# A change to a kernel

A Trainium2 kernel in Tile. Each change is traced through the code before it is run; then its result is given, and at the end why.

## The inputs

From the reference program:

~~~python
D_MODEL = 1024
BATCH = 1
SEQ = 1024
DEPTH = 1
CHUNK = 64
HEAD_DIM = 64
MIX_WIDTH = D_MODEL
A_HEADS = (MIX_WIDTH // 2) // HEAD_DIM
A_KV_HEADS = 2
A_GROUP = A_HEADS // A_KV_HEADS
A_WINDOW = 128
A_BAND_CHUNKS = -(-A_WINDOW // CHUNK) + 1
B_HEADS = (MIX_WIDTH - A_HEADS * HEAD_DIM) // HEAD_DIM
B_LEFT_CHUNKS = 8
B_BAND_CHUNKS = B_LEFT_CHUNKS + 1
B_MAX_REL = 128
D_FF = 4 * D_MODEL
EPS = 1e-6
NEG_INF = -1e30
QA_W = A_HEADS * HEAD_DIM
KA_W = A_KV_HEADS * HEAD_DIM
QB_W = B_HEADS * HEAD_DIM
PROJ_W = QA_W + 2 * KA_W + 3 * QB_W
kernel_name = "hybrid_swa_sink_chunk_relpos_block"
_drawn_inputs = setup_inputs
def setup_inputs(seed: int = 0) -> dict:
    key = jax.random.key(seed)
    ks = jax.random.split(key, 13)
    f32 = jnp.float32
    def nrm(k, shape, scale):
        return jax.random.normal(k, shape, f32) * scale
    return {
        "x": nrm(ks[0], (BATCH, SEQ, D_MODEL), 1.0),
        "norm1_g": 1.0 + nrm(ks[1], (DEPTH, D_MODEL), 0.02),
        "w_in": nrm(ks[2], (DEPTH, D_MODEL, PROJ_W), D_MODEL ** -0.5),
        "sinks_a": nrm(ks[3], (DEPTH, A_HEADS), 0.5),
        "rel_bias_b": nrm(ks[4], (DEPTH, B_HEADS, 2 * B_MAX_REL + 1), 0.1),
        "out_norm_a_g": 1.0 + nrm(ks[5], (DEPTH, QA_W), 0.02),
        "out_norm_b_g": 1.0 + nrm(ks[6], (DEPTH, QB_W), 0.02),
        "w_out": nrm(ks[7], (DEPTH, MIX_WIDTH, D_MODEL), MIX_WIDTH ** -0.5),
        "norm2_g": 1.0 + nrm(ks[8], (DEPTH, D_MODEL), 0.02),
        "w_ff1": nrm(ks[9], (DEPTH, D_MODEL, D_FF), D_MODEL ** -0.5),
        "w_ff2": nrm(ks[10], (DEPTH, D_FF, D_MODEL), D_FF ** -0.5),
        "final_norm_g": 1.0 + nrm(ks[11], (D_MODEL,), 0.02),
    }
def setup_inputs(seed=0):
    import zlib
    import numpy as np
    out = dict(_drawn_inputs(seed))
    spreads = {}
    factors = {'out_norm_a_g': 5.267, 'out_norm_b_g': 5.081, 'norm2_g': 3.961, 'final_norm_g': 2.823}
    for name, (base, spread) in spreads.items():
        noise = np.random.default_rng([zlib.crc32(name.encode()), seed]).standard_normal(out[name].shape)
        drawn = base * np.exp(spread * noise) if base else spread * noise
        out[name] = __import__('jax').numpy.asarray(drawn.astype(out[name].dtype))
    for name, factor in factors.items():
        out[name] = (out[name] * factor).astype(out[name].dtype)
    return out
~~~

## The kernel

This version passes the check below.

~~~python
from contextlib import ExitStack
import concourse.bass as bass
import concourse.tile as tile
from concourse import mybir
from concourse._compat import with_exitstack
from concourse.masks import make_identity
F32 = mybir.dt.float32
F32R = mybir.dt.float32r
AF = mybir.ActivationFunctionType
ALU = mybir.AluOpType
PSUM = bass.MemoryType.PSUM
DRAM = bass.MemoryType.DRAM
P = 128
SEQ = 1024
D = 1024
NK = D // P
TB = SEQ // P
HALF = 512
DFF = 4096
NQ = DFF // (4 * P)
HD = 64
EPS = 1e-6
NEG = -1e30
BIG = 3e38
QA0, KA0, VA0, QB0, KB0, VB0 = 0, 512, 640, 768, 1280, 1792
NPAGES = 35
GQ = 2
AHEAD1 = 2
AT_ONCE = 3
AHEAD2 = 2
LOAD2 = 3
LOOK_AHEAD = 2
START_FILL = 3
A_FILL = 7
B_FILL = (11, 14)
LAST_FILL = ((12, 9), (12, 10))
NEXT_AT = {(4, 2): (1, 2), (6, 4): (1, 1, 2, 2), (10, 4): (1, 3, 4, 7)}
POOL_NORM = ((1, 0), (1, 1))
@with_exitstack
def kernel_body(
    ctx: ExitStack,
    tc: tile.TileContext,
    x: bass.AP,
    xT: bass.AP,
    norm1_g: bass.AP,
    w_in: bass.AP,
    sinks: bass.AP,
    relb: bass.AP,
    dist: bass.AP,
    og: bass.AP,
    w_out: bass.AP,
    norm2_g: bass.AP,
    w_ff1: bass.AP,
    w_ff2: bass.AP,
    final_g: bass.AP,
    out: bass.AP,
):
    nc = tc.nc
    cp = ctx.enter_context(tc.tile_pool(name="cp", bufs=1))
    main = ctx.enter_context(tc.tile_pool(name="main", bufs=1))
    cv = ctx.enter_context(tc.tile_pool(name="cv", bufs=1))
    small = ctx.enter_context(tc.tile_pool(name="small", bufs=4))
    dp = ctx.enter_context(tc.tile_pool(name="dp", bufs=1, space=DRAM))
    def f(ap):
        return ap.bitcast(F32)
    def page(shape, name, dt=F32R):
        return main.tile(shape, dt, tag="pg", bufs=NPAGES, name=name)
    def stage(shape, name, dt=F32):
        return main.tile(shape, dt, tag="ws", bufs=3, name=name)
    ident = cp.tile([P, P], F32, name="ident")
    make_identity(nc, ident)
    ones = cv.tile([P, 1], F32, name="ones")
    nc.vector.memset(ones, 1.0)
    eps4 = cv.tile([P, 1], F32, name="eps4")
    nc.vector.memset(eps4, EPS / 4)
    nsink = cv.tile([P, 8], F32, name="nsink")
    psink = cv.tile([P, 8], F32, name="psink")
    ogc = cv.tile([P, 8], F32, name="ogc")
    g1c = cv.tile([P, 8], F32, name="g1c")
    nc.scalar.dma_start(g1c, norm1_g)
    warm = cv.tile([P, 1], F32, name="warm")
    nc.scalar.activation(warm, eps4, AF.Sqrt)
    small.tile([P, 120], F32, tag="pad", bufs=1, name="pad")
    last_load = [None]
    def load(dst, src, mark=False):
        ins = nc.sync.dma_start(dst, src)
        if last_load[0] is not None:
            dep = mybir.DependencyInfo(mybir.DependencyClass.NoSync, mybir.DependencyReason.DATA)
            tc.add_manual_dep(ins.ins, last_load[0], dep, reason="program order")
        if mark:
            last_load[0] = ins.ins.name
    pe_order = {"on": False, "last": None}
    def pe(ins):
        if pe_order["on"]:
            if pe_order["last"] is not None:
                dep = mybir.DependencyInfo(mybir.DependencyClass.NoSync, mybir.DependencyReason.DATA)
                tc.add_manual_dep(ins.ins, pe_order["last"], dep, reason="program order")
            pe_order["last"] = ins.ins.name
    def matmul(*args, **kw):
        pe(nc.tensor.matmul(*args, **kw))
    def transpose(*args):
        pe(nc.tensor.transpose(*args))
    def split_l(engine, lo, full, hi):
        engine.tensor_tensor(lo, full, f(hi), ALU.subtract)
    def rstd(ss, n, width, name, r=None):
        if r is None:
            r = small.tile([P, width], F32, tag=f"rs{width}", name=f"r_{name}")
        u = small.tile([P, width], F32, tag=f"ru{width}", bufs=2, name=f"u_{name}")
        w = small.tile([P, width], F32, tag=f"rw{width}", bufs=2, name=f"w_{name}")
        q = small.tile([P, width], F32, tag=f"rq{width}", bufs=2, name=f"q_{name}")
        nc.scalar.activation(u, ss, AF.Sqrt, bias=eps4, scale=1.0 / (4 * n))
        nc.vector.tensor_scalar(w, ss, 1.0 / (4 * n), EPS / 4, ALU.mult, ALU.add)
        nc.vector.reciprocal(q, u)
        if width == 1:
            nc.vector.tensor_scalar(w, w, q, u, ALU.mult, ALU.add)
        else:
            nc.vector.tensor_tensor(w, w, q, ALU.mult)
            nc.vector.tensor_tensor(w, w, u, ALU.add)
        nc.vector.reciprocal(r, w)
        return r
    def mm3(ps, a, b, start, stop, shared=False):
        matmul(ps, a[0], b[0], start=start, stop=False, skip_group_check=shared)
        matmul(ps, a[0], b[1], start=False, stop=False, skip_group_check=shared)
        matmul(ps, a[1], b[0], start=False, stop=stop, skip_group_check=shared)
    def load_weight(src, shape, name, low_engine, cuts=1, pieces=1):
        st = stage(shape, f"st_{name}")
        w = [page(shape, f"w{hl}_{name}") for hl in range(2)]
        def steps():
            n = shape[1] // cuts
            for i in range(0, shape[1], n):
                load(st[:, i : i + n], src[:, i : i + n])
                for j in range(i, i + n, n // pieces):
                    c = slice(j, j + n // pieces)
                    nc.scalar.activation(w[0][:, c], st[:, c], AF.Copy)
                    split_l(low_engine, w[1][:, c], st[:, c], w[0][:, c])
                yield
        if cuts > 1:
            return w, steps()
        for _ in steps():
            pass
        return w
    def dram(shape, name):
        return dp.tile(shape, F32, tag=name, name=name)
    yd = dram([8, P, 2, 2, HALF], "yd")
    hB = [dram([P, 2, D], f"hB{n}") for n in range(TB // 2)]
    ud = [[dram([P, 2, HALF], f"ud{n}_{p}") for p in range(1, 8)] for n in range(NQ)]
    ap_ = ExitStack()
    sp_ = ExitStack()
    sp = sp_.enter_context(tc.tile_pool(name="sp", bufs=1))
    sps = sp_.enter_context(tc.tile_pool(name="sps", bufs=1, space=PSUM))
    r1 = cv.tile([P, TB], F32, name="r1")
    R1 = page([P, SEQ], "R1", F32)
    xT_src = xT.rearrange("(k p) s -> p k s", p=P)
    nT = [[[page([P, 2, HALF], f"nT{t}{hl}{g}") for g in range(4)] for hl in range(2)] for t in range(2)]
    xs = {}
    def load_xT(t, k):
        if k % 2 == 0:
            xs[t] = sp.tile([P, 2, HALF], F32, tag="xs", bufs=6, name=f"xs{t}{k // 2}")
        src = xs[t][:, k % 2]
        nc.sync.dma_start(src, xT_src[:, k, t * HALF : (t + 1) * HALF])
        gain = g1c[:, k : k + 1]
        hi, lo = (nT[t][hl][k // 2][:, k % 2] for hl in range(2))
        nc.scalar.activation(hi, src, AF.Copy, scale=gain)
        nc.vector.scalar_tensor_tensor(lo, src, gain, f(hi), ALU.mult, ALU.subtract)
    def token_scales(t):
        ss = small.tile([P, 4], F32, tag="ss4", name=f"ss1_{t}")
        for b in range(4):
            tb = 4 * t + b
            xr = sp.tile([P, D], F32, tag="xr", bufs=4, name=f"xr{tb}")
            load(xr, x[tb * P : (tb + 1) * P, :], True)
            nc.scalar.activation(xr, xr, AF.Square, accum_out=ss[:, b : b + 1])
        rstd(ss, D, 4, f"n1_{t}", r1[:, 4 * t : 4 * t + 4])
    def scales_along(t):
        tp = sps.tile([P, HALF], F32, tag="r", bufs=2, name=f"r1_{t}")
        for b in range(4):
            transpose(tp[:, b * P : (b + 1) * P], r1[:, 4 * t + b : 4 * t + b + 1].to_broadcast([P, P]), ident)
        nc.scalar.activation(R1[:, t * HALF : (t + 1) * HALF], tp, AF.Copy)
    def project(acc, w, t, ks=range(NK)):
        for k in ks:
            n = [nT[t][hl][k // 2][:, k % 2, :] for hl in range(2)]
            mm3(acc, (w[0][:, k], w[1][:, k]), n, k == 0, k == NK - 1)
    def place(acc, kind, name, dst, t, low_engine):
        if name == "vA":
            st = page([P, 2, HALF], f"ts_{name}_{t}")
        else:
            st = main.tile([P, 2, HALF], F32R, tag="tst", bufs=2, name=f"ts_{name}_{t}")
        c = slice(t * HALF, (t + 1) * HALF)
        if kind == "v":
            nc.vector.tensor_tensor(f(st[:, 0]), acc, R1[:, c], ALU.mult)
            return lambda *where: turn_v(st, name, dst, t, *where)
        if kind[0] == "q":
            nc.vector.scalar_tensor_tensor(f(st[:, 1]), acc, HD**-0.5, R1[:, c], ALU.mult, ALU.mult)
        else:
            nc.vector.tensor_tensor(f(st[:, 1]), acc, R1[:, c], ALU.mult)
        nc.scalar.activation(st[:, 0], f(st[:, 1]), AF.Copy)
        split_l(low_engine, st[:, 1], f(st[:, 1]), st[:, 0])
        for hl in range(2):
            for s in range(2):
                src = f(st[s * HD : (s + 1) * HD, hl])
                if kind == "q":
                    nc.sync.dma_start(f(dst[s][hl * HD : (hl + 1) * HD, c]), src)
                else:
                    for rep in range(2):
                        nc.sync.dma_start(f(dst[2 * hl + s][rep * HD : (rep + 1) * HD, c]), src)
    def turn_v(st, name, dst, t, psum, tag, bufs):
        tp = psum.tile([P, 4, 2, HD], F32, tag=tag, bufs=bufs, name=f"vt_{name}_{t}")
        for b in range(4):
            transpose(tp[:, b].rearrange("p a c -> p (a c)"), f(st[:, 0, b * P : (b + 1) * P]), ident)
        hi = dst[t][:, :, :, :HD]
        nc.scalar.activation(hi, tp, AF.Copy)
        split_l(nc.vector, dst[t][:, :, :, HD:], tp, hi)
    def proj_weight(c0, name, low_engine, *cuts):
        return load_weight(w_in[:, c0 : c0 + P].rearrange("(k p) c -> p k c", p=P), [P, NK, P], name, low_engine, *cuts)
    def new_q(name):
        return [page([P, SEQ], f"Q{name}{s}") for s in range(2)]
    def new_k(name):
        return [page([P, SEQ], f"K{name}{s}") for s in range(4)]
    def new_v(name):
        return [page([P, 4, 2, 2 * HD], f"V{name}{t}") for t in range(2)]
    def in_proj(c0, kind, name, dst, new):
        w = proj_weight(c0, name, nc.gpsimd)
        yield
        later = None
        for t in range(2):
            acc = aps.tile([P, HALF], F32, tag="w", bufs=3, name=f"ip_{name}_{t}")
            for k in range(NK):
                project(acc, w, t, (k,))
                if k == 2 and later:
                    later(aps, "w", 3)
                if k == NK - 1:
                    if t == 0:
                        dst.extend(new(name))
                    later = place(acc, kind, name, dst, t, nc.gpsimd)
                yield
        if later:
            yield
            yield
            later(aps, "w", 3)
    dve, pool = nc.vector, nc.gpsimd
    KA, VA, Q = new_k("A"), new_v("A"), new_q("A0")
    first = [("k", KA0, "kA", KA), ("q", QA0, "qA0", Q), ("v", VA0, "vA", VA)]
    def load_steps(plan):
        for work in plan:
            if isinstance(work, int):
                load_xT(0, work)
            else:
                next(work)
    pe_order["on"] = True
    wk, k_steps = proj_weight(KA0, "kA", dve, 4)
    wq, q_steps = proj_weight(QA0, "qA0", dve, 4)
    load_steps([0, k_steps, 1, q_steps, 2, k_steps, 3, q_steps, 4, k_steps, 5, q_steps, 6, k_steps, 7, q_steps])
    wts = [wk, wq, proj_weight(VA0, "vA", pool)]
    token_scales(0)
    for k in range(NK):
        load_xT(1, k)
    token_scales(1)
    load(psink, sinks.partition_broadcast(P))
    load(ogc, og)
    def first_acc(n, t):
        return sps.tile([P, HALF], F32, tag=f"ip{n}{t}", bufs=1, name=f"ip_{first[n][2]}_{t}")
    def first_place(n, t, acc):
        kind, _, name, dst = first[n]
        return place(acc, kind, name, dst, t, nc.vector)
    accs = [first_acc(n, 0) for n in range(3)]
    for n, ks in [(n, (k, k + 1)) for k in range(0, NK, 2) for n in range(2)] + [(2, range(NK))]:
        project(accs[n], wts[n], 0, ks)
    accs0, accs = accs, [first_acc(n, 1) for n in range(3)]
    project(accs[0], wts[0], 1, (0, 1))
    scales_along(0)
    turns = [first_place(n, 0, accs0[n]) for n in range(3)]
    project(accs[0], wts[0], 1, range(2, NK))
    project(accs[1], wts[1], 1)
    Qs = [Q, [], [], []]
    ahead_A1 = in_proj(QA0 + P, "q", "qA1", Qs[1], new_q)
    next(ahead_A1)
    project(accs[2], wts[2], 1, (0, 1))
    turns[2](sps, "r", 2)
    project(accs[2], wts[2], 1, (2, 3))
    scales_along(1)
    first_place(0, 1, accs[0])
    first_place(1, 1, accs[1])
    project(accs[2], wts[2], 1, range(4, NK))
    turn_last = first_place(2, 1, accs[2])
    sp_.close()
    aps = ap_.enter_context(tc.tile_pool(name="aps", bufs=1, space=PSUM, reuse_waits="tile"))
    at = ap_.enter_context(tc.tile_pool(name="at", bufs=1, reuse_waits="tile"))
    padF = [at.tile([P, 2, 2 * P], F32R, name=f"padF{i}") for i in range(1)]
    padL = [at.tile([P, 2, 2 * P], F32R, name=f"padL{i}") for i in range(2)]
    for T in padF:
        nc.gpsimd.memset(f(T[:, :, P:]), 0.0)
    for T in padL:
        nc.gpsimd.memset(f(T[:, :, :P]), 0.0)
    pad_count = [0, 0]
    def window(kind, i):
        nb = min(i, 1 if kind == "A" else 4) + 1
        return i - nb + 1, nb * P
    def scores(kind, i, Q, K, S):
        k0, n = window(kind, i)
        if n > 512:
            parts = [(S[:, 0, :320], 0, 320), (S[:, 1, :320], 320, 320)]
        else:
            w = max(n, 2 * P)
            parts = [(S[:, 0, :w], 0, w)]
        for hl in range(2):
            for dst, o, w in parts:
                matmul(
                    dst, Q[:, i * P : (i + 1) * P], K[hl][:, k0 * P + o : k0 * P + o + w],
                    start=hl == 0, stop=hl == 1,
                )
    def exponentials(kind, i, bias, init, S, pr, nm, sm):
        k0, n = window(kind, i)
        w = (2 if kind == "A" else 5) * P
        bs = bias[:, w - n : w]
        if n > 512:
            v = lambda a: a.rearrange("p (a b) -> p a b", a=2)
            nc.vector.tensor_tensor_reduce(v(pr[:, :n]), S[:, :, :320], v(bs), -1.0, init, ALU.add, ALU.min, nm)
        else:
            nc.vector.tensor_tensor_reduce(pr[:, :n], S[:, 0, :n], bs, -1.0, init, ALU.add, ALU.min, nm)
        nc.scalar.activation(pr[:, :n], pr[:, :n], AF.Exp, bias=nm, scale=-1.0, accum_out=sm)
        return k0, n, pr
    def stats(name):
        return [small.tile([P, 4], F32, tag=t, name=f"{t}_{name}") for t in ("nm", "sm", "rc")]
    def split_transposed(tp, T, lo, hi):
        nc.scalar.activation(T[:, 0, lo:hi], tp, AF.Copy)
        split_l(nc.vector, T[:, 1, lo:hi], tp, T[:, 0, lo:hi])
    sq = {}
    class Pair:
        def __init__(self, kind, j, Q, K, V, y=None):
            self.kind, self.j, self.Q, self.K, self.V, self.y = kind, j, Q, K, V, y
            self.m = j if kind == "A" else 4 + j
            self.bias, self.out = [], {}
        def biases(self):
            if self.bias:
                return self.bias
            for s in range(2):
                h = 2 * self.j + s
                b = at.tile([P, 5 * P], F32, tag="bias", bufs=2, name=f"b_{self.kind}{h}")
                if self.kind == "A":
                    far = b[:, 2 * P : 4 * P]
                    nc.sync.dma_start(far, dist)
                    nc.gpsimd.tensor_scalar(b[:, : 2 * P], far, 2.0 ** -(h + 1), None, ALU.mult)
                else:
                    nc.sync.dma_start(b, relb[h])
                    nc.gpsimd.memset(b[:HD, 5 * P - HD :], NEG)
                    nc.gpsimd.memset(b[HD:, :HD], NEG)
                self.bias.append(b)
            return self.bias
        def rows(self, t):
            if t not in self.out:
                self.out[t] = (
                    at.tile([P, HALF], F32, tag="Y", bufs=2, name=f"Y{self.m}_{t}"),
                    at.tile([P, HALF], F32, tag="yc", bufs=1, name=f"yc{self.m}_{t}"),
                )
            return self.out[t]
        def finish(self, t):
            Y, yc = self.out[t]
            c = slice(t * HALF, (t + 1) * HALF)
            if self.j == 0 and t == 0:
                sq[self.kind] = page([P, SEQ], f"sq{self.kind}", F32)
            acc = sq[self.kind][:, c]
            if self.j == 0:
                nc.gpsimd.tensor_tensor(acc, Y, Y, ALU.mult)
            elif self.m == 7 and t == 1:
                nc.scalar.activation(yc, Y, AF.Square)
                nc.vector.tensor_tensor(acc, acc, yc, ALU.add)
            else:
                y2 = page([P, HALF], f"y2{t}_{self.m}", F32)
                nc.gpsimd.tensor_tensor(y2, Y, Y, ALU.mult)
                nc.gpsimd.tensor_tensor(acc, acc, y2, ALU.add)
            if self.y is None:
                y = page([P, 2, HALF], f"y{t}_{self.m}")
                split_y(y, Y, self.m)
                nc.sync.dma_start(yd[self.m, :, t], f(y))
            else:
                split_y(self.y[t], Y, self.m)
    class UnitA:
        def __init__(self, pair, i0):
            self.pair, self.i0, self.name = pair, i0, f"A{pair.j}_{i0}"
            self.first = [lambda s=s: self.score(s) for s in range(2)]
            self.second = [lambda: self.turn(0), lambda: self.turn(1), lambda: self.apply(0), lambda: self.apply(1)]
            self.P = {}
            self.T = {}
            self.banks = [[x for x in ((i0 - 1, (0,)), (i0 + 1, (1,))) if x[0] >= 0], [(i0, (0, 1))]]
        def score(self, s):
            p, j = self.pair, self.pair.j
            if s == 0:
                self.nm, self.sm, self.rc = stats(self.name)
                self.S = aps.tile([P, 2, 2, 2 * P], F32, tag="S", bufs=2, name=f"S_{self.name}")
            pt = at.tile([P, 5 * P], F32, tag="P", bufs=6, name=f"P_{self.name}_{s}")
            h = 2 * j + s
            for b in range(2):
                scores("A", self.i0 + b, p.Q[s], p.K[j // 2 :: 2], self.S[:, s, b : b + 1])
            for b in range(2):
                c = slice(2 * s + b, 2 * s + b + 1)
                self.P[b, s] = exponentials(
                    "A", self.i0 + b, p.biases()[s], nsink[:, h : h + 1],
                    self.S[:, s, b : b + 1], pt[:, b * 2 * P : (b + 1) * 2 * P], self.nm[:, c], self.sm[:, c],
                )
            if s == 0:
                return
            es = self.S[:, 0, 0, :4]
            for s in range(2):
                c = slice(2 * s, 2 * s + 2)
                nc.scalar.activation(es[:, c], self.nm[:, c], AF.Exp, bias=psink[:, 2 * j + s : 2 * j + s + 1])
            nc.vector.tensor_tensor(self.sm, self.sm, es, ALU.add)
            nc.vector.reciprocal(self.rc, self.sm)
            for (b, s), (k0, n, q) in self.P.items():
                engine = nc.gpsimd if (b, s) in POOL_NORM else nc.vector
                engine.tensor_scalar(q[:, :n], q[:, :n], self.rc[:, 2 * s + b : 2 * s + b + 1], None, ALU.mult)
        def turn(self, u):
            tp = aps.tile([P, HALF], F32, tag="w", bufs=3, name=f"pt_{self.name}_{u}")
            T = self.T[u] = at.tile([P, 2, HALF], F32R, tag="PT", bufs=3, name=f"T_{self.name}_{u}")
            col = 0
            for kb, qs in self.banks[u]:
                for b in qs:
                    for s in range(2):
                        k0, _, q = self.P[b, s]
                        transpose(tp[:, col : col + P], q[:, (kb - k0) * P : (kb - k0 + 1) * P], ident)
                        col += P
            split_transposed(tp[:, :col], T, 0, col)
        def apply(self, u):
            p = self.pair
            if u == 0:
                self.av = aps.tile([P, 2, 2, P], F32, tag="av", bufs=1, name=f"av_{self.name}")
            av = self.av.rearrange("p a b c -> p (a b c)")
            col = 0
            for n, (kb, qs) in enumerate(self.banks[u]):
                w = 2 * P * len(qs)
                for hl in range(2):
                    matmul(
                        av[:, qs[0] * 2 * P : qs[0] * 2 * P + w], p.V[kb // 4][:, kb % 4, p.j // 2],
                        self.T[u][:, hl, col : col + w],
                        start=u == 0 and n == 0 and hl == 0, stop=u == 1 and hl == 1, skip_group_check=True,
                    )
                col += w
            if u == 0:
                return
            ym, yc = p.rows(self.i0 // 4)
            c = slice(self.i0 % 4 * P, (self.i0 % 4 + 2) * P)
            v = lambda a: a.rearrange("p (a b) -> p a b", a=2)
            for s in range(2):
                row = slice(s * HD, (s + 1) * HD)
                nc.scalar.activation(v(yc[row, c]), self.av[HD:, :, s, :], AF.Copy)
                nc.vector.tensor_tensor(v(ym[row, c]), self.av[:HD, :, s, :], v(yc[row, c]), ALU.add)
            if self.i0 % 4 == 2:
                p.finish(self.i0 // 4)
    class UnitB:
        def __init__(self, pair, s, t):
            self.pair, self.s, self.t, self.h = pair, s, t, 2 * pair.j + s
            self.i0, self.name = 4 * t, f"B{self.h}_{t}"
            self.kbs = list(range(max(0, self.i0 - 4), self.i0 + 4))
            self.first = [lambda b=b: self.score(b) for b in range(4)]
            self.second = [lambda n=n: self.step(n) for n in range(len(self.kbs) + 2)]
            self.P = {}
            self.T = {}
        def score(self, b):
            p, h = self.pair, self.h
            if b == 0:
                self.nm, self.sm, self.rc = stats(self.name)
            c = slice(b, b + 1)
            S = aps.tile([P, 2, 512], F32, tag="S", bufs=2, name=f"S_{self.name}_{b}")
            pt = at.tile([P, 5 * P], F32, tag="P", bufs=6, name=f"P_{self.name}_{b}")
            scores("B", self.i0 + b, p.Q[self.s], p.K[self.s :: 2], S)
            k0, n, q = self.P[self.i0 + b] = exponentials(
                "B", self.i0 + b, p.biases()[self.s], BIG, S, pt, self.nm[:, c], self.sm[:, c],
            )
            nc.vector.reciprocal(self.rc[:, c], self.sm[:, c])
            nc.vector.tensor_scalar(q[:, :n], q[:, :n], self.rc[:, c], None, ALU.mult)
        def step(self, n):
            if n < len(self.kbs):
                self.turn(self.kbs[n])
            if n > 1:
                self.apply(self.kbs[n - 2])
        def span(self, kb):
            return range(max(kb, self.i0), min(kb + 4, self.i0 + 3) + 1)
        def turn(self, kb):
            qs = self.span(kb)
            w = len(qs) * P
            tp = aps.tile([P, HALF], F32, tag="w", bufs=3, name=f"pt_{self.name}_{kb}")
            for n, i in enumerate(qs):
                k0, _, q = self.P[i]
                transpose(tp[:, n * P : (n + 1) * P], q[:, (kb - k0) * P : (kb - k0 + 1) * P], ident)
            c0 = (qs[0] - self.i0) * P
            if w == P:
                front = c0 == 0
                pads = padF if front else padL
                T = pads[pad_count[front] % len(pads)]
                pad_count[front] += 1
                lo = 0 if front else P
                c0 -= lo
                split_transposed(tp[:, :w], T, lo, lo + P)
                w = 2 * P
            else:
                T = at.tile([P, 2, HALF], F32R, tag="PT", bufs=3, name=f"T_{self.name}_{kb}")
                split_transposed(tp[:, :w], T, 0, w)
            self.T[kb] = (T, c0, w)
        def apply(self, kb):
            p = self.pair
            first, last = kb == self.kbs[0], kb == self.kbs[-1]
            if first:
                self.av = aps.tile([P, HALF], F32, tag="av", bufs=1, name=f"av_{self.name}")
            T, c0, w = self.T[kb]
            for hl in range(2):
                matmul(
                    self.av[:, c0 : c0 + w], p.V[kb // 4][:, kb % 4, self.s], T[:, hl, :w],
                    start=first and hl == 0, stop=last and hl == 1, skip_group_check=True,
                )
            if not last:
                return
            ym, yc = p.rows(self.t)
            row = slice(self.s * HD, (self.s + 1) * HD)
            nc.scalar.activation(ym[row], self.av[:HD], AF.Copy)
            nc.scalar.activation(yc[row], self.av[HD:], AF.Copy)
            if self.s:
                engine = nc.vector if p.m == 7 and self.t == 1 else nc.gpsimd
                engine.tensor_tensor(ym, ym, yc, ALU.add)
                p.finish(self.t)
    def split_y(y, src, m):
        gain = ogc[:, m : m + 1]
        nc.scalar.activation(y[:, 0], src, AF.Copy, scale=gain)
        nc.vector.scalar_tensor_tensor(y[:, 1], src, gain, f(y[:, 0]), ALU.mult, ALU.subtract)
    def new_y(m):
        return [page([P, 2, HALF], f"y{t}_{m}") for t in range(2)]
    def group_rstd(kind, psum, tag, bufs, r):
        ps = psum.tile([P, TB], F32, tag=tag, bufs=bufs, name=f"ss_{kind}")
        for tb in range(TB):
            matmul(ps[:, tb : tb + 1], sq[kind][:, tb * P : (tb + 1) * P], ones, start=True, stop=True)
        return rstd(ps, HALF, TB, f"g{kind}", r)
    nc.vector.tensor_scalar(nsink, psink, -1.0, None, ALU.mult)
    def load_y(m):
        y = new_y(m)
        for t in range(2):
            nc.sync.dma_start(f(y[t]), yd[m, :, t])
        return y
    def out_weight(m):
        return load_weight(w_out[m * P : (m + 1) * P, :], [P, D], f"o{m}", pool, 1, 2)
    hres = {}
    def out_proj_step(ps, ys, ws, q, tb, c):
        y = ys[q][tb // 4][:, :, tb % 4 * P : (tb % 4 + 1) * P]
        mm3(ps, (y[:, 0], y[:, 1]), [v[:, c] for v in ws[q]], q == 0, q == 3)
    class Filler:
        def __init__(self):
            self.queue = []
            self.due = 0.0
        def add(self, name, work, started=False):
            self.queue.append([name, work, started])
        def ready(self, n):
            for item in self.queue[:n]:
                if not item[2]:
                    next(item[1])
                    item[2] = True
        def step(self):
            while self.queue:
                self.ready(2)
                try:
                    next(self.queue[0][1])
                    return
                except StopIteration:
                    self.queue.pop(0)
        def steps(self, n):
            self.due += n
            while self.due >= 1:
                self.due -= 1
                self.step()
        def finish(self, name):
            while any(q[0] == name for q in self.queue):
                self.step()
    def interleave(unit, nexts, n_fill):
        rows = len(unit.second)
        at_row = NEXT_AT.get((rows, len(nexts)), [n * rows // len(nexts) for n in range(len(nexts))])
        done = 0
        for r, work in enumerate(unit.second):
            work()
            while done < len(nexts) and at_row[done] <= r:
                nexts[done]()
                done += 1
            fill.steps(n_fill / rows)
    def out_proj_a():
        ys, ws = [], []
        for m in range(4):
            ys.append(load_y(m))
            ws.append(out_weight(m))
        yield
        for tb in range(TB):
            h = hres[tb] = page([P, D], f"h{tb}", F32)
            nc.sync.dma_start(h, x[tb * P : (tb + 1) * P, :])
            for dh in range(2):
                c = slice(dh * HALF, (dh + 1) * HALF)
                ps = aps.tile([P, HALF], F32, tag="w", bufs=3, name=f"op_A_{tb}_{dh}")
                for q in range(4):
                    out_proj_step(ps, ys, ws, q, tb, c)
                    if q == 3:
                        nc.vector.scalar_tensor_tensor(h[:, c], ps, rA[:, tb : tb + 1], h[:, c], ALU.mult, ALU.add)
                    yield
    fill = Filler()
    units = []
    fill.add("A1", ahead_A1, True)
    for j in range(4):
        if j > 1:
            fill.add(f"A{j}", in_proj(QA0 + j * P, "q", f"qA{j}", Qs[j], new_q))
        pair = Pair("A", j, Qs[j], KA, VA)
        units += [(UnitA(pair, i0), f"A{j}", A_FILL) for i0 in range(0, TB, 2)]
    y7 = new_y(7)
    for j in range(4):
        Q, K, V = [], [], []
        fill.add(f"B{j}", in_proj(KB0 + j * P, "k", f"kB{j}", K, new_k))
        fill.add(f"B{j}", in_proj(QB0 + j * P, "q", f"qB{j}", Q, new_q))
        fill.add(f"B{j}", in_proj(VB0 + j * P, "v", f"vB{j}", V, new_v))
        pair = Pair("B", j, Q, K, V, y7 if j == 3 else None)
        units += [(UnitB(pair, s, t), f"B{j}", B_FILL[t] if j < 3 else LAST_FILL[t][s]) for t in range(2) for s in range(2)]
    fill.add("out", out_proj_a())
    ahead = []
    def look_ahead(n):
        while len(ahead) < n and todo:
            unit, name, _ = todo.pop(0)
            fill.finish(name)
            ahead.append(unit)
            yield from unit.first
    todo = list(units)
    ys, ws = [], []
    for n, piece in enumerate(look_ahead(LOOK_AHEAD)):
        piece()
        fill.steps(START_FILL)
        if n == 1:
            turn_last(aps, "w", 3)
    for unit, name, n_fill in units:
        if unit.name == "B2_0":
            rA = group_rstd("A", aps, "w", 3, None)
        ahead.remove(unit)
        if unit is units[-1][0]:
            for m in (4, 5, 6):
                ys.append(load_y(m))
                ws.append(out_weight(m))
        interleave(unit, list(look_ahead(LOOK_AHEAD if unit.name[0] == "A" else 1)), n_fill)
    fill.finish("out")
    rB = small.tile([P, TB], F32, tag="rB", bufs=1, name="rB")
    for m in (7,):
        ys.append(load_y(m) if m < 7 else y7)
        ws.append(out_weight(m))
    ap_.close()
    mp_ = ExitStack()
    mp = mp_.enter_context(tc.tile_pool(name="mp", bufs=1, reuse_waits="tile"))
    mps = mp_.enter_context(tc.tile_pool(name="mps", bufs=1, space=PSUM, reuse_waits="tile"))
    def flat(t):
        return t.rearrange("p a b -> p (a b)")
    def page2(shape, name, dt=F32):
        return mp.tile(shape, dt, tag="pg2", bufs=10, name=name)
    def tst(shape, name):
        return main.tile(shape, F32, tag="tst", bufs=2, name=name)
    def pair_psum(name):
        return mps.tile([P, 2, HALF], F32, tag="ab", bufs=3, name=name)
    g2b = mp.tile([P, D], F32, tag="gb", name="g2b")
    nc.sync.dma_start(g2b, norm2_g.partition_broadcast(P))
    opb = {}
    def out_proj_b(tb, qs):
        if 0 in qs:
            opb[tb] = pair_psum(f"op_B_{tb}")
        for q in qs:
            for dh in range(2):
                out_proj_step(opb[tb][:, dh], ys, ws, q, tb, slice(dh * HALF, (dh + 1) * HALF))
            turn()
    rows = {}
    def rows2(tb, meanwhile=()):
        h = hres.pop(tb)
        ps = flat(opb.pop(tb))
        nc.vector.scalar_tensor_tensor(ps, ps, rB[:, tb : tb + 1], h, ALU.mult, ALU.add)
        ss = small.tile([P, 1], F32, tag="ss", name=f"ss2_{tb}")
        nc.scalar.activation(h, ps, AF.Square, accum_out=ss)
        for work in meanwhile:
            work()
        r = rstd(ss, D, 1, f"n2_{tb}")
        nc.scalar.activation(h, ps, AF.Copy)
        nc.sync.dma_start(hB[tb // 2][:, tb % 2], h)
        if tb % 4 < 2:
            rows[tb] = main.tile([P, 2, HALF], F32, tag="tst", bufs=2, name=f"n2_{tb}")
        else:
            rows[tb] = page([P, 2, HALF], f"n2_{tb}", F32)
        nc.vector.scalar_tensor_tensor(flat(rows[tb]), ps, r, g2b, ALU.mult, ALU.mult)
    X, F, S = {}, {}, {}
    turns = []
    def turn():
        if turns:
            for work in turns.pop(0):
                work()
    def part(n):
        return slice(n * 2 * P, (n + 1) * 2 * P)
    def turned(half, d, n, g):
        tp = mps.tile([P, 2, 2 * P], F32, tag="tp", bufs=2, name=f"tp_{half}{d}_{n}{g}")
        for k in range(2):
            for b in range(2):
                src = rows[4 * half + 2 * n + b][:, d]
                transpose(tp[:, k, b * P : (b + 1) * P], src[:, (2 * g + k) * P : (2 * g + k + 1) * P], ident)
        return tp
    def operand(p, n, g, src, engine):
        if p not in X:
            X[p] = [[page([P, 2, HALF], f"X{p}{hl}{i}") for i in range(2)] for hl in range(2)]
        hi, lo = (X[p][hl][g][:, :, part(n)] for hl in range(2))
        nc.scalar.activation(hi, src, AF.Copy)
        split_l(engine, lo, src, hi)
    def first_half(d, n, g):
        if (d, g) not in F:
            F[d, g] = page2([P, 2, HALF], f"F{d}{g}")
        full = F[d, g][:, :, part(n)]
        nc.scalar.activation(full, turned(0, d, n, g), AF.Copy)
        operand(1 + d, n, g, full, pool)
    held = {}
    def second_half(n, g):
        if g not in S:
            F[2, g] = page([P, 2, HALF], f"F2{g}", F32)
            S[g] = page2([P, 2, HALF], f"S3_{g}", F32)
        a11, _, a22 = (F[d, g][:, :, part(n)] for d in range(3))
        nc.scalar.activation(a22, turned(1, 1, n, g), AF.Copy)
        tp = held[n, g] = turned(1, 0, n, g)
        dve.tensor_tensor(S[g][:, :, part(n)], a11, tp, ALU.subtract)
        dve.tensor_tensor(tp, tp, a22, ALU.add)
    def replace(p, n):
        for g in range(2):
            tp = held[n, g]
            a11, a12, _ = (F[d, g][:, :, part(n)] for d in range(3))
            if p == 6:
                dve.tensor_tensor(tp, tp, a11, ALU.subtract)
            else:
                dve.tensor_tensor(tp, a12, tp, ALU.subtract)
    def banked(p, n):
        for g in range(2):
            operand(p, n, g, held[n, g], dve)
    def combined(p, n):
        for g in range(2):
            operand(p, n, g, (F[2, g] if p == 4 else S[g])[:, :, part(n)], dve)
    def steps(*works):
        turns.append([lambda f=f, a=a: f(*a) for f, *a in works])
    chores = {(0, 5): ((7, 0), (7, 1)), (0, 6): ((4, 0), (4, 1))}
    w1s = {}
    def load1(n, blocks=((0, 0), (0, 1), (1, 0), (1, 1))):
        if n < NQ:
            for kh, j in blocks:
                src = w_ff1[kh * HALF : (kh + 1) * HALF, n * HALF + j * 2 * P : n * HALF + (j + 1) * 2 * P]
                w1s[n, kh, j] = (page1 if j else stage)([P, 4, 2 * P], f"w1_{n}_{kh}{j}")
                load(w1s[n, kh, j], src.rearrange("(k p) c -> p k c", p=P))
    def page1(shape, name, dt=F32):
        return page(shape, name, dt)
    def sum_of(a, b, op, name, engine, alloc):
        t = alloc(name)
        engine.tensor_tensor(t, a, b, op)
        return t
    def second_operands(src, made, p, name, engine, alloc):
        if p == 1:
            return src(0, 0)
        if p == 2:
            return src(1, 0)
        if p == 3:
            return src(1, 1)
        a, b = {
            5: lambda: (src(0, 1), src(0, 0)),
            6: lambda: (src(1, 1), made[5]),
            7: lambda: (src(1, 1), src(0, 1)),
            4: lambda: (src(1, 0), made[6]),
        }[p]()
        made[p] = sum_of(a, b, ALU.subtract, name, engine, alloc)
        return made[p]
    def split(full, name, engine, alloc):
        w = [alloc(f"{name}{hl}", hl) for hl in range(2)]
        nc.scalar.activation(w[0], full, AF.Copy)
        split_l(engine, w[1], full, w[0])
        return w
    wops, wsum = {}, {}
    def prepare1(n, p, at):
        if n >= NQ or (n, p) in wops:
            return
        made = wsum.setdefault(n, {})
        second = page2 if at < 2 or at > 4 else page1
        t = second_operands(
            lambda i, j: w1s[n, i, j], made, p, f"T{n}_{p}", dve, lambda name: second([P, 4, 2 * P], name)
        )
        wops[n, p] = split(t, f"W{n}_{p}", pool, lambda name, hl: (second if hl else page1)([P, 4, 2 * P], name, F32R))
    chains = {}
    def product1(n, p):
        a, c = chains.setdefault(n, [None, None])
        if p in (1, 5, 2):
            ps = pair_psum(f"f1_{n}_{p}")
            if p == 1:
                chains[n][0] = ps
            if p == 5:
                chains[n][1] = ps
        else:
            ps = c if p == 3 else a
        hi, lo = wops.pop((n, p))
        for u in range(2):
            cols = slice(u * P, (u + 1) * P)
            for k in range(4):
                x2 = [X[p][hl][k // 2][:, k % 2] for hl in range(2)]
                mm3(ps[:, u], (hi[:, k, cols], lo[:, k, cols]), x2, k == 0 and p in (1, 5, 2), k == 3, True)
                if k % 2:
                    turn()
        kept = saved.setdefault(n, {})
        ps = flat(ps)
        if p in (1, 5, 6):
            if p == 5 and n:
                kept[p] = tst([P, 2 * HALF], f"k{n}_{p}")
            else:
                kept[p] = page2([P, 2 * HALF], f"k{n}_{p}")
            nc.scalar.activation(kept[p], ps, AF.Copy)
            return
        v = tst([P, 2 * HALF], f"v{n}") if p == 4 else kept[{3: 6, 7: 5, 2: 1}[p]]
        if p == 7 or (n, p) == (0, 2):
            dve.tensor_tensor(v, ps, v, ALU.add)
            dve.scalar_tensor_tensor(v, v, 0.0, v, ALU.max, ALU.mult)
        else:
            if p != 4:
                dve.tensor_tensor(ps, ps, v, ALU.add)
            nc.scalar.activation(v, ps, AF.Relu)
            dve.tensor_tensor(v, ps, v, ALU.mult)
        if p != 4:
            put(n, {3: 2, 7: 4, 2: 1}[p], v)
            return
        u00, u01, u11, u10 = kept[1], kept[6], kept[5], v
        dve.tensor_tensor(u11, u10, u11, ALU.add)
        put(n, 5, u11)
        dve.tensor_tensor(u10, u00, u10, ALU.subtract)
        put(n, 7, u10)
        dve.tensor_tensor(u00, u11, u00, ALU.subtract)
        put(n, 6, u00)
        dve.tensor_tensor(u01, u01, u00, ALU.subtract)
        put(n, 3, u01)
    def put(n, p, v):
        nc.sync.dma_start(flat(ud[n][p - 1]), v)
    saved = {}
    order1 = [(0, 1), (0, 2), (1, 1)] + [(0, p) for p in (5, 6, 3, 7)] + [(1, 5), (0, 4)]
    order1 += [(1, p) for p in (6, 3, 7, 2, 4)]
    order1 += [(n, p) for n in range(2, NQ) for p in (1, 5, 6, 3, 7, 2, 4)]
    out_proj_b(0, range(3))
    out_proj_b(1, range(3))
    group_rstd("B", mps, "tp", 2, rB)
    out_proj_b(0, (3,))
    out_proj_b(1, (3,))
    rows2(0)
    rows2(1)
    load1(0)
    for tb in range(2, TB):
        if tb in (3, 5):
            for d in range(2):
                for g in range(2):
                    steps((first_half, d, tb // 4, g))
        if tb == 7:
            steps((second_half, 0, 0))
            steps()
            steps((second_half, 0, 1))
            steps((banked, 5, 0))
        out_proj_b(tb, range(4))
        rows2(tb, [lambda: replace(6, 0)] if tb == 7 else ())
        if tb in (4, 5):
            prepare1(0, tb - 3, tb - 4)
        if tb == 5:
            load1(1, ((0, 0),))
    prepare1(1, 1, 2)
    load1(1, ((0, 1), (1, 0), (1, 1)))
    banked(6, 0)
    replace(3, 0)
    banked(3, 0)
    for _ in range(4):
        steps()
    for g in range(2):
        steps((second_half, 1, g))
        steps()
    steps((banked, 5, 1))
    steps((replace, 6, 1))
    steps()
    steps((banked, 6, 1))
    steps((replace, 3, 1))
    steps()
    steps((banked, 3, 1))
    u2s, w2s = {}, {}
    def load2u(n, p):
        u2s[n, p] = page([P, 2, HALF], f"u{n}_{p}", F32)
        nc.sync.dma_start(u2s[n, p], ud[n][p - 1])
    def load2w(n, i, j):
        if (n, i, j) not in w2s:
            w2s[n, i, j] = page([P, 2, HALF], f"w2_{n}_{i}{j}", F32)
            src = w_ff2[n * HALF + i * 2 * P : n * HALF + (i + 1) * 2 * P, j * HALF : (j + 1) * HALF]
            nc.sync.dma_start(w2s[n, i, j], src.rearrange("(a p) c -> p a c", p=P))
        return w2s[n, i, j]
    reads = {
        1: ((0, 0),), 5: ((0, 1), (0, 0)), 6: ((1, 1),), 3: ((1, 1),), 7: ((1, 1), (0, 1)), 2: ((1, 0),), 4: ((1, 0),),
    }
    order2 = []
    for g in range(NQ // GQ):
        for p in (1, 5, 6, 3, 7, 2, 4) if g < NQ // GQ - 1 else (1, 2, 5, 6, 3, 7, 4):
            order2 += [(g, p, g * GQ + n) for n in range(GQ)]
    def fetch2(at):
        if at < len(order2):
            _, p, n = order2[at]
            load2u(n, p)
            for ij in reads[p]:
                load2w(n, *ij)
    ops2, made_b, ready2 = {}, {}, set()
    def prepare2(at):
        if at >= len(order2) or order2[at][1:] in ready2:
            return
        _, p, n = order2[at]
        ready2.add((p, n))
        high = lambda name, hl: (page if at <= 3 * GQ else page3)([P, 2, HALF], name, F32R)
        third = lambda name, hl: stage([P, 2, HALF], name, F32R) if hl and at > AHEAD2 else high(name, hl)
        temp = lambda name: page([P, 2, HALF], name, F32)
        a = u2s.pop((n, p))
        b = second_operands(lambda i, j: w2s[n, i, j], made_b.setdefault(n, {}), p, f"Z{n}_{p}", dve, temp)
        ops2[n, p] = split(a, f"U{n}_{p}", pool if p in (1, 2, 3, 4) else dve, high), split(b, f"V{n}_{p}", dve, third)
    for at, (n, p) in enumerate(order1):
        if p == 3 and n > 0:
            load1(n + 1)
        ahead1 = at + (AHEAD1 + 1 if at < AT_ONCE else AHEAD1)
        if ahead1 < len(order1):
            prepare1(*order1[ahead1], ahead1)
        product1(n, p)
        for work in chores.get((n, p), ()):
            combined(*work)
        if n == NQ - 1:
            if p == 6:
                for i in range(LOAD2):
                    fetch2(i)
            if p in (3, 7, 2):
                prepare2({3: 0, 7: 1, 2: 2}[p])
    mp_.close()
    fp = ctx.enter_context(tc.tile_pool(name="fp", bufs=1, reuse_waits="tile"))
    fps = ctx.enter_context(tc.tile_pool(name="fps", bufs=1, space=PSUM, reuse_waits="tile"))
    def page3(shape, name, dt=F32):
        return fp.tile(shape, dt, tag="pg3", bufs=10, name=name)
    acc = {}
    def load_acc(i, j):
        for n in range(2):
            acc[i, j, n] = page([P, 2, HALF], f"C{i}{j}{n}", F32)
            nc.sync.dma_start(acc[i, j, n], hB[2 * i + n][:, :, j * HALF : (j + 1) * HALF])
    gfb = fp.tile([P, D], F32, tag="gb", name="gfb")
    banks, gains = {}, []
    def product2(g, p, n):
        first, last = n == g * GQ, n == (g + 1) * GQ - 1
        chain = "a" if p in (1, 6, 7, 4) else "b" if p == 2 else "c"
        if first and p in (1, 5, 2) and (g, p) != (0, 5):
            for ch in ("a", "c") if (g, p) == (0, 1) else chain:
                banks[ch] = [
                    fps.tile([P, 2, HALF], F32, tag=f"{'ab'[(ch != 'a') ^ g % 2]}{b}", bufs=1, name=f"f2_{g}_{ch}_{b}")
                    for b in range(2)
                ]
        ps = banks[chain]
        (uh, ul), (wh, wl) = ops2.pop((n, p))
        for q in range(4):
            c = slice(q * P, (q + 1) * P)
            for i in range(2):
                mm3(
                    ps[q // 2][:, q % 2], (uh[:, i, c], ul[:, i, c]), (wh[:, i], wl[:, i]),
                    first and i == 0 and p in (1, 5, 2), last and i == 1, True,
                )
        return last
    into = {1: (0, 0), 5: (1, 1), 6: (0, 1), 3: (0, 1), 7: (1, 1), 2: (0, 0), 4: (1, 0)}
    def add_up(p, q2):
        ps = banks["a" if p in (1, 6, 7, 4) else "b" if p == 2 else "c"][q2]
        c = acc[(*into[p], q2)]
        nc.vector.tensor_tensor(flat(c), flat(ps), flat(c), ALU.add)
    def final(tb):
        i, n, b = tb // 4, tb % 4 // 2, tb % 2
        h = [acc[i, j, n][:, b] for j in range(2)]
        tmp = page([P, D], f"fo_{tb}", F32)
        cs = [slice(j * HALF, (j + 1) * HALF) for j in range(2)]
        last = tb == 7
        base = eps4
        u, w, q, r = (small.tile([P, 1], F32, tag=f"{t}f", name=f"{t}f_{tb}") for t in "uwqr")
        for j in (1, 0):
            ss = small.tile([P, 1], F32, tag="ssf", bufs=6, name=f"ssf_{tb}_{j}")
            nc.scalar.activation(tmp[:, cs[j]], h[j], AF.Square, accum_out=ss)
            if j or last:
                (pool if j else dve).tensor_tensor(tmp[:, cs[j]], h[j], gfb[:, cs[j]], ALU.mult)
            if j:
                base = small.tile([P, 1], F32, tag="bsf", bufs=4, name=f"bsf_{tb}")
                dve.tensor_scalar(base, ss, 1.0 / (4 * D), EPS / 4, ALU.mult, ALU.add)
        nc.scalar.activation(u, ss, AF.Sqrt, bias=base, scale=1.0 / (4 * D))
        dve.tensor_scalar(w, ss, 1.0 / (4 * D), base, ALU.mult, ALU.add)
        yield
        dve.reciprocal(q, u)
        dve.tensor_scalar(w, w, q, u, ALU.mult, ALU.add)
        dve.reciprocal(r, w)
        if last:
            dve.tensor_scalar(tmp[:, cs[0]], tmp[:, cs[0]], r, None, ALU.mult)
        else:
            dve.scalar_tensor_tensor(tmp[:, cs[0]], h[0], r, gains[0][:, cs[0]], ALU.mult, ALU.mult)
        nc.scalar.activation(tmp[:, cs[1]], tmp[:, cs[1]], AF.Copy, scale=r)
        for j in range(2):
            nc.sync.dma_start(out[tb * P : (tb + 1) * P, cs[j]], tmp[:, cs[j]])
        yield
    finals = []
    def start_final(tb):
        finals.append(final(tb))
        next(finals[-1])
    def end_final():
        next(finals.pop(0))
    for at, (g, p, n) in enumerate(order2[:-GQ]):
        fetch2(at + LOAD2)
        prepare2(at + AHEAD2)
        if at in (0, 1, 3, 5):
            load_acc(*into[{0: 1, 1: 5, 3: 6, 5: 4}[at]])
        if at == 6:
            nc.sync.dma_start(gfb, final_g.partition_broadcast(P))
        if product2(g, p, n):
            for q2 in range(2):
                add_up(p, q2)
        if (g, p) == (NQ // GQ - 1, 3) and n % GQ == GQ - 1:
            gains.append(fps.tile([P, D], F32, tag=f"{'ab'[1 ^ g % 2]}0", bufs=1, name="gains"))
            nc.scalar.activation(gains[0], gfb, AF.Copy)
        if (g, p) == (NQ // GQ - 1, 7):
            tb = 2 * (n % GQ)
            start_final(tb)
            start_final(tb + 1)
            end_final()
            end_final()
    g, p, n0 = order2[-GQ]
    for q in (0, 2, 1, 3):
        for n in range(n0, n0 + GQ):
            (uh, ul), (wh, wl) = ops2[n, p]
            c = slice(q * P, (q + 1) * P)
            for i in range(2):
                mm3(banks["a"][q // 2][:, q % 2], (uh[:, i, c], ul[:, i, c]), (wh[:, i], wl[:, i]), False, n > n0 and i == 1, True)
        h = acc[1, 0, q // 2][:, q % 2]
        nc.vector.tensor_tensor(h, banks["a"][q // 2][:, q % 2], h, ALU.add)
        if finals:
            end_final()
        start_final(4 + q)
    end_final()
_INS = [
    "x", "xT", "norm1_g", "w_in", "sinks_a", "relb", "dist", "og", "w_out", "norm2_g", "w_ff1", "w_ff2", "final_norm_g",
]
def _lay_out(inputs):
    import numpy as np
    a = {n: np.ascontiguousarray(v) for n, v in inputs.items()}
    rel = a["rel_bias_b"][0]
    far = np.repeat(rel[:, 256:], 512, axis=1)
    ext = np.concatenate([far, rel[:, 255:0:-1]], axis=1)
    band = np.stack([ext[:, 127 - p : 127 - p + 640] for p in range(128)], axis=1)
    d = -np.abs(128 + np.arange(128)[:, None] - np.arange(256)[None, :]).astype(np.float32)
    d[:64, 192:] = NEG
    d[64:, :64] = NEG
    og = np.concatenate([a["out_norm_a_g"][0], a["out_norm_b_g"][0]]).reshape(8, 128).T
    lay = {
        "x": a["x"][0], "xT": a["x"][0].T, "norm1_g": a["norm1_g"][0].reshape(8, 128).T, "w_in": a["w_in"][0], "sinks_a": a["sinks_a"][0],
        "relb": band, "dist": d, "og": og, "w_out": a["w_out"][0], "norm2_g": a["norm2_g"][0],
        "w_ff1": a["w_ff1"][0], "w_ff2": a["w_ff2"][0], "final_norm_g": a["final_norm_g"],
    }
    return {n: np.ascontiguousarray(lay[n]) for n in _INS}
def build(arrays):
    import concourse.bacc as _bacc
    nc = _bacc.Bacc("TRN2", target_bir_lowering=False, num_devices=1)
    args = [nc.dram_tensor(f"in_{n}_dram", arrays[n].shape, F32, kind="ExternalInput").ap() for n in _INS]
    args.append(nc.dram_tensor("out_0_dram", (SEQ, D), F32, kind="ExternalOutput").ap())
    with tile.TileContext(nc, schedule_with_timeline_sim=True) as tc:
        kernel_body(tc, *args)
    return nc
def kernel(**inputs):
    from concourse.bass_utils import run_bass_kernel_spmd as _run
    arrays = _lay_out(inputs)
    nc = build(arrays)
    r = _run(nc, [{f"in_{n}_dram": v for n, v in arrays.items()}], core_ids=[0])
    return r.results[0]["out_0_dram"].reshape(1, SEQ, D)
~~~

## The check

Each version is built for the chip and then run in the instruction-level simulator with its race detector on. The run must end, and the outputs must be finite and agree with the reference within bounds. A version can fail by a data race, a semaphore race, a deadlock, NaN or inf, wrong values, a read of memory that it has not written, or a refusal by the build. The simulator fills memory that was never written with NaN and refuses most reads of bytes that still belong to an earlier tile. Tile gives a tile its slot at its first write; tiles of one tag take their slots in the order in which the code first writes them, while other ready work may be reordered; a deadlock over slots is found when the kernel is built.

## Change 1, to the kernel above

~~~diff
--- before.py
+++ after.py
@@ -729,7 +729,7 @@
             operand(p, n, g, (F[2, g] if p == 4 else S[g])[:, :, part(n)], dve)
     def steps(*works):
         turns.append([lambda f=f, a=a: f(*a) for f, *a in works])
-    chores = {(0, 5): ((7, 0), (7, 1)), (0, 6): ((4, 0), (4, 1))}
+    chores = {(0, 6): ((7, 0), (7, 1)), (0, 3): ((4, 0), (4, 1))}
     w1s = {}
     def load1(n, blocks=((0, 0), (0, 1), (1, 0), (1, 1))):
         if n < NQ:
@@ -825,8 +825,8 @@
     def put(n, p, v):
         nc.sync.dma_start(flat(ud[n][p - 1]), v)
     saved = {}
-    order1 = [(0, 1), (0, 2), (1, 1)] + [(0, p) for p in (5, 6, 3, 7)] + [(1, 5), (0, 4)]
-    order1 += [(1, p) for p in (6, 3, 7, 2, 4)]
+    order1 = [(0, 1), (0, 2), (1, 1), (1, 2)] + [(0, p) for p in (5, 6, 3, 7)] + [(1, 5), (0, 4)]
+    order1 += [(1, p) for p in (6, 3, 7, 4)]
     order1 += [(n, p) for n in range(2, NQ) for p in (1, 5, 6, 3, 7, 2, 4)]
     out_proj_b(0, range(3))
     out_proj_b(1, range(3))
@@ -857,17 +857,14 @@
     banked(6, 0)
     replace(3, 0)
     banked(3, 0)
-    for _ in range(4):
+    for _ in range(7):
         steps()
-    for g in range(2):
-        steps((second_half, 1, g))
-        steps()
-    steps((banked, 5, 1))
-    steps((replace, 6, 1))
+    steps((second_half, 1, 0))
     steps()
+    steps((second_half, 1, 1))
+    steps((banked, 5, 1), (replace, 6, 1))
     steps((banked, 6, 1))
     steps((replace, 3, 1))
-    steps()
     steps((banked, 3, 1))
     u2s, w2s = {}, {}
     def load2u(n, p):
~~~

### Trace

1. The hunks.
- Hunk 1: `chores` move one product later: `combined(7, ·)` after (0,6), `combined(4, ·)` after (0,3). Touches X[7], X[4] (tag "pg"), reads S[g] (pg2) and F[2,g].
- Hunk 2: (1,2) moves from near the end of n=1 to position 3 of `order1`. Touches `chains`, PSUM tag "ab" (bufs=3), `kept`, tags "tst", "pg2", "pg", and the `at` handed to `prepare1`.
- Hunk 3: the `turns` queue gets 7 empty entries, then 7 entries; the "tp" tiles (bufs=2) in `held` are touched.

2. New `order1`: at0 (0,1), 1 (0,2), 2 (1,1), 3 (1,2), 4 (0,5), 5 (0,6), 6 (0,3), 7 (0,7), 8 (1,5), 9 (0,4), 10 (1,6), 11 (1,3), 12 (1,7), 13 (1,4). That is 14 entries, as before.

3. Turns left from the tb loop. `out_proj_b(tb, range(4))` calls `turn()` 4 times. At tb 3, 5 and 7, 4 entries are queued and 4 are popped, so the queue is empty before the new steps.

4. Turn schedule. `product1` calls `turn()` at k=1 and k=3 for each u, so 4 per product.
- (0,1): entries 1-4, empty.
- (0,2): 5-7 empty, 8 = second_half(1,0).
- (1,1): 9 empty, 10 second_half(1,1), 11 banked 5 + replace 6, 12 banked 6.
- (1,2): 13 replace 3, 14 banked 3.
Are X[5], X[6], X[3] complete before their readers? X[5] is first read at at4, X[6] at at5 and X[3] at at6. All are complete by at3. `replace(6,1)` loops over both g and follows entry 10, so `held[1,0]` and `held[1,1]` exist.

5. "tp" slots. `second_half(1,0)` takes one temporary tile and then a held one. `second_half(1,1)` takes a temporary in the freed slot and then a held one. Two held tiles fill bufs=2 until entry 14, and nothing else asks for "tp" in between. No cycle forms.

6. Chores. X[7] is written after at5 and read at at7. X[4] is written after at6 and read at at9. S[g] and F[2,g] part 1 are written at entries 8 and 10, both earlier.

7. `prepare1`. `ahead1 = at+3` for at<3, else at+2. So at0 prepares (1,2) with at=3, at1 (0,5), at2 (0,6), at3 (0,6) again (still in `wops`, so it returns), at4 (0,3), at5 (0,7), at6 (1,5), at7 (0,4), at8 (1,6), at9 (1,3), at10 (1,7), at11 (1,4), at12 (2,1).
- (1,2) needs `w1s[1,1,0]`, loaded by `load1(1, ((0, 1), (1, 0), (1, 1)))` before the loop.
- `made[5]` precedes 6 and `made[6]` precedes 4 for both n.
- (2,1) needs `load1(2)`, issued at at11 where p == 3.

8. Values of (1,2). It takes a fresh `pair_psum`, starts with `start` at k == 0, and uses `v = kept[1]` from at2. It runs `ps += v`, Relu into v, `v = ps*v`, then `put(1, 1, v)`. (1,4) later reads `kept[1]` as u00, `kept[6]` from (1,3) and `kept[5]` from (1,7). All are final by at13, and `put` reads v before `u00` is overwritten, in code order.

9. Tag "ab", 3 slots. In allocation order:
- a0 (at0) is chain a, last read in (0,4) at at9.
- b0 (at1) is read and freed within at1.
- a1 (at2) lives to at13.
- b1 (at3) takes b0's slot and is freed at the end of at3.
- c0 (at4) takes that slot and is last read in (0,3) at at6.
- c1 (at8) takes it again and lives to at11.
- a2 (at14) finds free slots.
The peak is 3. The old `opb` tiles are freed by `rows2(7)`.

10. Tag "ws" (stage, 3 slots): w1_0_00, w1_0_10, w1_1_00, w1_1_10. The fourth needs a release. Does moving its first reader to at0 close a cycle?
- w1_0_00 is read by prepare (0,1) and by `5: src(0, 1), src(0, 0)`, which is prepared at at1.
- w1_0_10 is last read by prepare (0,4), at at7. w1_1_00 is last read by prepare (1,5), at at6.
- So w1_1_10 waits for T0_5, the DVE subtract in prepare (0,5).
- In the passing order, prepare (0,5) came at at0 and w1_1_10 was first read much later. Now its reader, prepare (1,2), is coded at at0, before prepare (0,5) at at1.

11. Is T0_5 blocked by tag order?
- Prepare (1,2) has at=3, so `second = page1`. W1_20 and W1_21 are both "pg" tiles, first written by `nc.scalar.activation(w[0], full, AF.Copy)` and `split_l`, with `full = w1s[1,1,0]`.
- Prepare (0,5) has at=4. `at < 2 or at > 4` is false, so `second = page1` and T0_5 is also a "pg" tile.
- Tiles of one tag are first written in the order the code writes them. T0_5's first write therefore comes after the first writes of W1_20 and W1_21.
- W1_20's write reads w1_1_10. The load of w1_1_10 is its first write and needs a "ws" slot.

12. Is any "ws" slot free earlier? The earlier stage tiles st_o4..st_o7 are released after their splits. The three live ones are w1_0_00, w1_0_10 and w1_1_00.
- w1_0_00 is released only after T0_5.
- w1_0_10 is released after T0_4 (at=9, pg2), which needs `made[6]`, which needs `made[5]` = T0_5.
- w1_1_00 is released after T1_5 (at=8, pg2). In pg2, T1_5 follows T0_6 (prepared with at=5, coded at at2), and T0_6 reads T0_5.
Every release path runs through T0_5.

13. The cycle: load w1_1_10 waits for a "ws" slot → the slot waits for T0_5 → T0_5 ("pg") waits for the first write of W1_20 ("pg", earlier in code) → W1_20 reads w1_1_10. In the passing version, w1_1_11 ("pg", loaded right after w1_1_10) is also coded before T0_5. The `load` dependency is on `last_load`, marked only in `token_scales`, so w1_1_11 does not wait for w1_1_10 and no cycle formed there. The new reader at at0 is what closes it.

14. Remaining places, briefly.
- "tst": kept (1,5) at at8 and v0 at at9 fill 2 slots. v0 is freed by its put, and v1 comes at at13. This fits.
- "pg" and "pg2" peaks shift, with `kept[1]` of n=1 living as before and X[7], X[4] arriving later. A full total was not formed.
- No new operand kind is introduced.

15. Weighing. The values, the PSUM chains and the turn schedule hold. The slot cycle of step 13 follows from the code order and bufs=3 of "ws", independent of timing, and it should be met when the kernel is built, before any run. The expected result is a deadlock over slots.

Verdict before the run: it deadlocks (chance of passing: 7 in 100).

### Result

The version deadlocked.

~~~text
DeadlockException: Deadlock detected!
Tile w1_1_10_5117 (needed by I-5118, InstDMACopy from kernel.py::86) is waiting for a slot of tag 'ws' of pool 'main' (bufs=3); all of that tag's slots are held by w1_0_00_4731, w1_0_10_4735, w1_1_00_4987.
If the tiles on a line above must be live at the same time, raise bufs= for their tag or give some of them another tag.
  line 1054, in kernel: nc = build(arrays)
  line 1048, in build: with tile.TileContext(nc, schedule_with_timeline_sim=True) as tc:
~~~

## Trying a fix

Step 13 found this cycle. `w1_1_10` waits in `ws` (bufs=3) behind `w1_0_00`, `w1_0_10` and `w1_1_00`. The repair must put the `pg` tile `T0_5` ahead of `W1_20` in code, keeping (1,2) at its new place in `order1`.

~~~diff
--- before.py
+++ after.py
@@ -867,4 +867,5 @@
     steps((replace, 3, 1))
     steps((banked, 3, 1))
+    prepare1(0, 5, 4)
     u2s, w2s = {}, {}
     def load2u(n, p):
~~~

`T0_5` now needs only loaded blocks, so it frees `w1_0_00` and `w1_1_10` can load before `W1_20`. The call in the loop finds (0,5) in `wops` and returns. The risk is `pg`: 32 live pages plus five exceed 35, but `W0_10` and `W0_20` are freed by products (0,1) and (0,2), which need nothing later. `W0_60` waits for (1,1) at most. `pg2` reaches ten at (1,1) and fits. A pass is likely. Chance of passing: 86 in 100.

The patched version passed the check.

The patched version passed: no deadlock remains, and its values and its "pg" and "pg2" totals hold in the check; it was not run on a chip. The patch cures the fault, since it removes the wait of T0_5 behind W1_20. The change stays whole. What it gives up is that W1_20 and W1_21 now take their "pg" slots after the three tiles of (0,5). The same call at the start of trip at=0, before (1,2) is prepared, would give the same code order. The "must" of the try is too strong: a fourth "ws" slot, or another tag for T0_5, would also cut this cycle if there is room for it; neither was run.

## Why change 1 failed

The deciding rule is the check's: tiles of one tag are first written in code order, so a tile inherits every wait of the tiles of its tag that the code writes earlier.

What protected these lines was the order of preparation. In the passing kernel (0,5) was prepared at at=0 and `w1_1_10` was first read at at=10, so T0_5 released a holder first. The message names only the slot wait; the path through T0_5 comes from the code.

On a chip. The build stops while the instructions are being ordered, so no program exists and nothing reaches a chip.

The trace in hindsight. Steps 10 to 13 decided it, and they hold on recount: four "ws" tiles for three slots, T0_5 behind W1_20 in "pg", and every release through T0_5.

Step 14 left the "pg" and "pg2" totals unformed, and the failing build does not settle them. The patched version passes with the same `order1`, turns and chores, and with (0,5) prepared before (1,2). That settles, in the build, its own slot totals and, in the simulator, the values and PSUM chains of steps 4 to 9.

To carry over. When a change moves a tile's first reader earlier, count the live tiles of that tile's tag at that point against bufs. If it must wait for a slot, check whether the instruction that frees each holder first-writes a tile of a tag in which the moved reader's output now comes earlier in code, or waits, through data or through the order of another tag, for an instruction that does. The cycle closes only if every holder's release depends on the moved reader; one release that does not depend on the moved reader is enough to avoid it.
